# A change to a kernel

A Trainium2 kernel in Tile for eight cores. Each change is traced through the code before it is run; then its result is given, and at the end why.

## The inputs

From the reference program:

~~~python
D_MODEL = 1024
BATCH = 1
SEQ = 256
DEPTH = 1
DEC_BATCH = 1
DEC_SEQ = 2048
PAST_LEN = 256
GRID_W = 64
CONV_DIM = 512
CONV_WIDTH = 31
N_HEADS = 8
QK_NOPE = 64
QK_ROPE = 32
V_DIM = 64
Q_LORA = 256
KV_LORA = 128
N_EXPERTS = 16
EXPERT_FF = 512
EC_FACTOR = 2
ROPE_BASE = 10000.0
Q_BLOCK = 128
EPS = 1e-6
IN_SIZES = (2 * CONV_DIM, Q_LORA, KV_LORA, QK_ROPE, 2 * D_MODEL)
IN_COLS = sum(IN_SIZES)
IN_SPLITS = tuple(int(s) for s in np.cumsum(IN_SIZES)[:-1])
kernel_name = 'hybrid_conformer_mla_ec_moe_diffusion_step'
~~~

The reference program's inputs, by name, type and shape, before any split over the cores:

~~~text
x_prompt: bfloat16 [1, 256, 1024]
x_sample: bfloat16 [1, 2048, 1024]
cache_ckv: bfloat16 [1, 1, 256, 128]
cache_kpe: bfloat16 [1, 1, 256, 32]
c: bfloat16 [1, 1024]
c_ctx: bfloat16 [1024]
w_ada: bfloat16 [1, 1024, 6144]
b_ada: bfloat16 [1, 6144]
norm1: bfloat16 [1, 1024]
w_in: bfloat16 [1, 1024, 3488]
conv_dw: bfloat16 [1, 31, 512]
conv_dw_b: bfloat16 [1, 512]
conv_ln_g: bfloat16 [1, 512]
conv_ln_b: bfloat16 [1, 512]
w_conv_out: bfloat16 [1, 512, 1024]
q_norm: bfloat16 [1, 256]
w_qb: bfloat16 [1, 256, 768]
kv_norm: bfloat16 [1, 128]
w_kvb: bfloat16 [1, 128, 1024]
w_o_mla: bfloat16 [1, 512, 1024]
w_out: bfloat16 [1, 1024, 1024]
norm2: bfloat16 [1, 1024]
w_router: bfloat16 [1, 1024, 16]
w_e_gate: bfloat16 [1, 16, 1024, 512]
w_e_up: bfloat16 [1, 16, 1024, 512]
w_e_down: bfloat16 [1, 16, 512, 1024]
final_norm: bfloat16 [1024]
~~~

## The kernel

This version passes the check below. Parts that the changes do not touch are left out, as marked.

~~~python
import numpy as np
import ml_dtypes
import concourse.bass as bass
from concourse.libnrt import PhysicalAddress
from concourse.replica_groups import get_dma_mask_from_physical, logical_to_physical_core_id
from concourse import mybir
F32 = mybir.dt.float32
F32R = mybir.dt.float32r
F16 = mybir.dt.float16
BF16 = mybir.dt.bfloat16
I32 = mybir.dt.int32
U32 = mybir.dt.uint32
AF = mybir.ActivationFunctionType
OP = mybir.AluOpType
AX = mybir.AxisListType
ALL = ("core_a", "core_b", "hbm")
GROUPS = [list(range(8))]
EPS = 1e-6
def input_shard_spec():
    return {
        "w_ada": (None, None, ALL),
        "b_ada": (None, ALL),
        "w_qb": (None, None, ALL),
        "w_kvb": (None, None, ALL),
        "w_e_gate": (None, ALL, None, None),
        "w_e_up": (None, ALL, None, None),
        "w_e_down": (None, ALL, None, None),
    }
def _tables():
    n, half = 2048, 16
    rows = n // 64
    r = np.repeat(np.arange(rows), 64).astype(np.float32)
    c = np.tile(np.arange(64), rows).astype(np.float32)
    fr = (10000.0 ** (-np.arange(0, half, 2, dtype=np.float32) / half)).astype(np.float32)
    ar, ac = r[:, None] * fr, c[:, None] * fr
    cos = np.concatenate([np.cos(ar), np.cos(ar), np.cos(ac), np.cos(ac)], 1).astype(np.float32)
    sin = np.concatenate([-np.sin(ar), np.sin(ar), -np.sin(ac), np.sin(ac)], 1).astype(np.float32)
    tok = np.concatenate([cos, sin], 1)
    return tok, np.ascontiguousarray(tok.T)
def kernel(tc, ins, outs, dbg=None):
    nc = tc.nc
    P = 128
# ... lines 43 to 66 left out
    NR = 4
# ... lines 68 to 71 left out
    caps = np.tile(np.array([256.0, 32.0], np.float32), (128, 1))
# ... lines 73 to 87 left out
    with es:
        const = es.enter_context(tc.tile_pool(name="const", bufs=1))
        dram = es.enter_context(tc.tile_pool(name="dram", bufs=1, space=bass.MemoryType.DRAM))
        ps = es.enter_context(tc.tile_pool(name="ps", bufs=4, space=bass.MemoryType.PSUM))
        wk = es.enter_context(tc.tile_pool(name="wk", bufs=2))
        arena = es.enter_context(tc.tile_pool(name="arena", bufs=1))
        def A(shape, dt, off, name):
            return arena.tile(shape, dt, name=name, offset=off)
        R2, R3, R4, R5, R6, R7, R8, R9, R10 = 55808, 88064, 103936, 112128, 122304, 135456, 144672, 149792, 157984
        def mmt(shape=None, dt=F32):
            return ps.tile(shape or [P, 512], dt, tag="mm", bufs=4, name="mmt")
        def dump(name, ap, eng=None):
            if dbg is not None and name in dbg:
                (eng or nc.sync).dma_start(dbg[name], ap)
        V, S, G, T = nc.vector, nc.scalar, nc.gpsimd, nc.tensor
        id32 = const.tile([P, P], F32, name="id32")
        id16 = const.tile([P, P], F16, name="id16")
        idbf = const.tile([P, P], BF16, name="idbf")
        vrows = const.tile([64, P], BF16, name="vrows")
# ... lines 107 to 114 left out
        nc.sync.dma_start(vrows[8:16, :], ins["c_ctx"][:].rearrange("(k p) -> k p", p=P))
        nc.scalar.dma_start(idbf[:], c_idbf[:, :])
        nc.sync.dma_start(vrows[16:24, :], ins["norm1"][0, :].rearrange("(k p) -> k p", p=P))
        nc.scalar.dma_start(vrows[24:30, :], ins["b_ada"][0, :].rearrange("(k p) -> k p", p=P))
# ... lines 119 to 122 left out
        dwr = const.tile([31, 512], BF16, name="dwr")
# ... lines 124 to 134 left out
        nc.sync.dma_start(id32[:], c_id32[:, :])
        nc.sync.dma_start(id16[:], c_id16[:, :])
        nc.sync.dma_start(winA[:, :, 1024:1440], wisrc[:, :, 1024:1440])
        qkg = const.tile([P, 384], BF16, name="qkg")
        nc.sync.dma_start(qkg[:, 0:256], ins["q_norm"][0:1, :].broadcast_to([P, 256]))
        nc.sync.dma_start(qkg[:, 256:384], ins["kv_norm"][0:1, :].broadcast_to([P, 128]))
        rtok = const.tile([P, 3, 64], F32, name="rtok")
# ... lines 142 to 144 left out
        mask = const.tile([P, 2], F32, name="mask")
        nc.sync.dma_start(mask[:], c_msk[bass.ds(pid, 1), :, :].rearrange("o p t -> (o p) t"))
        wkv = const.tile([P, 128], BF16, name="wkv")
        nc.sync.dma_start(wkv[:], ins["w_kvb"][0])
        wqr = const.tile([P, 2, 96], BF16, name="wqr")
        nc.sync.dma_start(wqr[:], ins["w_qb"][0].rearrange("(k p) c -> p k c", p=P))
        cck = const.tile([P, 2, 128], BF16, name="cck")
        nc.sync.dma_start(cck[:], ins["cache_ckv"][0, 0].rearrange("(a p) f -> p a f", p=P))
        ckp = const.tile([P, 2, 32], BF16, name="ckp")
# ... lines 154 to 157 left out
        nc.sync.dma_start(rfeat[64:128, :], c_feat[:, :])
        wco = A([P, 4, 1024], BF16, R4, "wco")
        for q4 in range(4):
            c0 = 1440 + q4 * 512
# ... lines 162 to 164 left out
        partS = dram.tile([2048, 1024], BF16, name="partS")
        partP = dram.tile([256, 1024], BF16, name="partP")
        zt = const.tile([P, 512], BF16, name="zt")
# ... lines 168 to 170 left out
        onesh = const.tile([P, P], F16, name="onesh")
        V.memset(onesh[:], 1.0 / 512)
        onesb = const.tile([P, P], BF16, name="onesb")
        V.memset(onesb[:], 1.0 / 512)
        epst = const.tile([P, 1], F32, name="epst")
        V.memset(epst[:], EPS)
        negh = const.tile([P, 4], F32, name="negh")
        V.memset(negh[:], -0.5)
        pv = mmt([P, 512], BF16)
        T.transpose(pv[:, 0:64], vrows[:], idbf[0:64, 0:64])
        vc = const.tile([P, 64], F32, name="vc")
        V.tensor_copy(vc[:], pv[:, 0:64])
        sg = wk.tile([P, 16], F32, name="sg")
        S.activation(sg[:], vc[:, 0:16], AF.Tanh, scale=0.5)
        sl = wk.tile([P, 16], F32, name="sl")
        V.scalar_tensor_tensor(sl[:], sg[:], 1.0, vc[:, 0:16], OP.add, OP.mult)
        V.tensor_scalar(sl[:], sl[:], 0.5, None, OP.mult)
        st = const.tile([P, 8, 4], F16, name="st")
# ... lines 189 to 195 left out
        mtmp = wk.tile([P, 6, 4], F32, name="mtmp")
        V.tensor_copy(mtmp[:].rearrange("p a b -> p (a b)"), pm[:, 0:24])
        mloc = const.tile([P, 6, 2], F32, name="mloc")
        V.tensor_tensor(mloc[:], mtmp[:, :, 0:2], mtmp[:, :, 2:4], OP.add)
        V.tensor_tensor(mloc[:], mloc[:], vc[:, 24:30].unsqueeze(2).to_broadcast([P, 6, 2]), OP.add)
        mall = const.tile([P, 8, 12], F32, name="mall")
        with tc.collective(replica_groups=GROUPS, shared_outs=[mall[:]], sems=1) as cc:
            (recv,) = cc.sems
            inc = cc.remote_dma_broadcast_einops(mall[:], mloc[:].rearrange("p a b -> p (a b)"), remote_sem=recv, repeat="R p f -> S p R f")
            cc.wait_inc(recv, inc, acquire=[mall[:]])
        ss = const.tile([P, 4], F32, name="ss")
        V.memset(ss[:], 1.0)
        rs = const.tile([P, 4], F32, name="rs")
        xT = A([P, 8, 348], F32, R2 + 18432, "xT")
        xs = [None] * 3
        for t in (1, 0, 2):
            n = 128 if t < 2 else 92
            junk = wk.tile([P, 1024], BF16, name="junk", bufs=1)
            S.activation(junk[0:n, :], xt[0:n, t, :], AF.Square, accum_out=ss[0:n, t:t + 1])
        G.tensor_scalar(rs[:], ss[:], 1.0 / 1024, EPS, OP.mult, OP.add)
        G.tensor_tensor(rs[:], rs[:], negh[:], OP.pow)
# ... lines 217 to 220 left out
        for k in range(8):
            px = mmt()
            for t in range(3):
                n = 128 if t < 2 else 92
                T.transpose(px[:, t * 128:t * 128 + n], xs[t][0:n, k * 128:(k + 1) * 128], id32[0:n, 0:n])
            (S.copy if k % 2 else V.tensor_copy)(xT[:, k, :], px[:, 0:348])
        mv = mall[:].rearrange("p r (j w) -> p (r j) w", w=2)
        a1 = const.tile([P, 8, 2], F32, name="a1")
# ... lines 229 to 232 left out
        for k in range(8):
            htmp = wk.tile([P, 288], F32, name="htmp")
            for (a, b, w) in ((0, 62, 1), (62, 348, 0)):
                V.tensor_scalar(hh[:, k, a:b], xT[:, k, a:b], a1[:, k, w:w + 1], sh1[:, k, w:w + 1], OP.mult, OP.add)
            for (a, b, w) in ((30, 62, 1), (62, 318, 0)):
                S.activation(htmp[:, a - 30:b - 30], xT[:, k, a:b], AF.Identity, bias=sh1[:, k, w:w + 1], scale=a1[:, k, w:w + 1])
            G.tensor_tensor(hl[:, k, :], htmp[:], hh[:, k, 30:318], OP.subtract)
        for (a, m) in ((0, 0), (15, 1), (318, 0), (333, 1)):
# ... lines 241 to 243 left out
        TT = ((0, 32), (32, 128), (160, 128))
        kvout = const.tile([32, 160], BF16, name="kvout")
        qs = const.tile([P, 6], F32, name="qs")
        V.memset(qs[:], 1.0)
        qr = const.tile([P, 6], F32, name="qr")
        pqs = [ps.tile([P, 512], F32, tag=tg, bufs=2, name="pq") for tg in ("o", "o", "st")]
        for t, (o, n) in enumerate(TT):
            for k in range(8):
                T.matmul(pqs[t][0:n, 0:416], hh[:, k, 30 + o:30 + o + n], winA[:, k, 1024:1440], start=(k == 0), stop=False)
        qkvs = []
        for t, (o, n) in enumerate(TT):
            pq = pqs[t]
            for k in range(8):
                T.matmul(pq[0:n, 0:416], hl[:, k, o:o + n], winA[:, k, 1024:1440], start=False, stop=(k == 7))
            qkv = A([P, 416], F32, R2 + 6144 + t * 1664, f"qkv{t}")
            V.tensor_copy(qkv[0:n, :], pq[0:n, 0:416])
            junk = wk.tile([P, 1024], BF16, name="junk", bufs=1)
            S.activation(junk[0:n, 0:256], pq[0:n, 0:256], AF.Square, accum_out=qs[0:n, 2 * t:2 * t + 1])
            S.activation(junk[0:n, 256:384], pq[0:n, 256:384], AF.Square, accum_out=qs[0:n, 2 * t + 1:2 * t + 2], scale=float(2 ** 0.5))
            qkvs.append(qkv)
        for t, (o, n) in enumerate(TT):
            c = slice(2 * t, 2 * t + 2)
            G.tensor_scalar(qr[:, c], qs[:, c], 1.0 / 256, EPS, OP.mult, OP.add)
            G.tensor_tensor(qr[:, c], qr[:, c], negh[:, 0:2], OP.pow)
# ... lines 268 to 273 left out
            ksw = wk.tile([P, 32], F32, name="ksw")
# ... lines 275 to 288 left out
            pt3 = pt[:, 0:384].rearrange("p (b c) -> p b c", b=3)[:, :, 0:n]
            S.copy(snd[:, 0:3, o:o + n], pt3)
            S.copy(snd[64:96, 6, o:o + n], pt[0:32, 384:384 + n])
            V.tensor_tensor(snd[:, 3:6, o:o + n], pt3, snd[:, 0:3, o:o + n], OP.subtract)
            V.tensor_tensor(snd[96:128, 6, o:o + n], pt[0:32, 384:384 + n], snd[64:96, 6, o:o + n], OP.subtract)
        gat = A([P, 8, 7, 288], F16, R2, "gat")
        kvd = dram.tile([32, 8, 160], BF16, name="kvd")
# ... lines 296 to 302 left out
        for ch in range(4):
            T.transpose(pdw[:, ch * 32:ch * 32 + 31], dwr[:, ch * 128:(ch + 1) * 128], idbf[0:31, 0:31])
        dwT = const.tile([P, 4, 32], BF16, name="dwT")
        V.tensor_scalar(dwT[:, :, 0:31], pdw[:, 0:128].rearrange("p (a b) -> p a b", a=4)[:, :, 0:31], 0.5, None, OP.mult)
        hgb = const.tile([P, 8], F32, name="hgb")
        V.tensor_scalar(hgb[:], vc[:, 34:42], 0.5, None, OP.mult)
        diags = []
        for ch in range(4):
            dg = A([P, 31, 128], BF16, (R3, R3 + 7936, R7, R3)[ch], f"diag{ch}")
            diags.append(dg)
            G.tensor_tensor(dg[:], idbf[:].unsqueeze(1).to_broadcast([P, 31, 128]), dwT[:, ch, 0:31].unsqueeze(2).to_broadcast([P, 31, 128]), OP.mult)
        vt = A([P, 4, 348], F16, R6, "vt")
        cv = A([P, 4, 288], F32, R6 + 2784, "cv")
        cvh = A([P, 4, 288], F16, R6 + 9696, "cvh")
        for ch in range(4):
            pb = mmt()
            for k in range(8):
                T.matmul(pb[:, 0:348], winA[:, k, 512 + ch * 128:640 + ch * 128], hh[:, k, :], start=(k == 0), stop=(k == 7))
            sgb = wk.tile([P, 348], F32, name="sgb", bufs=1)
            S.activation(sgb[:], pb[:, 0:348], AF.Tanh, scale=0.5)
            pa = mmt()
            for k in range(8):
# ... lines 325 to 327 left out
        def conv_taps():
            for ch in range(4):
                pc = ps.tile([P, 512], F32, tag="o", bufs=2, name="pc")
                for tap in range(31):
                    T.matmul(pc[:, 0:318], diags[ch][:, tap, :], vt[:, ch, tap:tap + 318], start=(tap == 0), stop=(tap == 30))
                    if tap % 4 == 3:
                        yield
                S.activation(cv[:, ch, 0:32], pc[:, 0:32], AF.Identity, bias=vc[:, 30 + ch:31 + ch])
                S.activation(cv[:, ch, 32:288], pc[:, 62:318], AF.Identity, bias=vc[:, 30 + ch:31 + ch])
                V.tensor_copy(cvh[:, ch, :], cv[:, ch, :])
                yield
        cs = A([P, 4, 288], F16, R6 + 9696, "cs")
        def conv_norm():
            pmu = mmt()
            for ch in range(4):
                T.matmul(pmu[:, 0:288], onesh[:], cvh[:, ch, :], start=(ch == 0), stop=(ch == 3))
            sqb = A([P, 4, 288], BF16, R6 + 7392, "sqb")
            V.tensor_tensor(cv[:], cv[:], pmu[:, 0:288].unsqueeze(1).to_broadcast([P, 4, 288]), OP.subtract)
            S.activation(sqb[:], cv[:], AF.Square)
            yield
            yield
            pva = mmt()
            for ch in range(4):
                T.matmul(pva[:, 0:288], onesb[:], sqb[:, ch, :], start=(ch == 0), stop=(ch == 3))
            lr = A([P, 288], F32, R6 + 12000, "lr")
            S.activation(lr[:], pva[:, 0:288], AF.Sqrt, bias=epst[:, 0:1])
            V.reciprocal(lr[:], lr[:])
            V.tensor_tensor(cv[:], cv[:], lr[:].unsqueeze(1).to_broadcast([P, 4, 288]), OP.mult)
# ... lines 356 to 362 left out
        mrow = const.tile([P, 2, 48], F32, name="mrow")
        V.tensor_copy(mrow[:], mv.rearrange("p g w -> p w g"))
        t2 = wk.tile([P, 2, 8], F32, name="t2")
# ... lines 366 to 371 left out
        mr = const.tile([96, P], F32, name="mr")
        V.tensor_copy(mr[:], pr[0:96, 0:128])
        mr16 = const.tile([96, P], F16, name="mr16")
        V.tensor_copy(mr16[:], pr[0:96, 0:128])
        mdram = dram.tile([2, 48, P], F32, name="mdram")
        nc.sync.dma_start(mdram[:].rearrange("w g p -> (w g) p"), mr[:])
        mdram16 = dram.tile([2, 48, P], F16, name="mdram16")
        nc.sync.dma_start(mdram16[:].rearrange("w g p -> (w g) p"), mr16[:])
        wq = const.tile([P, 2, 128], BF16, name="wq")
# ... lines 381 to 383 left out
        KA = A([97, 2560], F32R, 0, "KA")
        QA = A([97, 2304], F32R, 10240, "QA")
        ckT = A([P, 256], BF16, 19456, "ckT")
        ckP = A([P, 2, 8, 32], F16, 19968, "ckP")
        VA = A([P, 20, 128], F16, R8, "VA")
# ... lines 389 to 391 left out
        id32r = const.tile([P, P], F32R, name="id32r")
        V.tensor_copy(id32r[:], id32[:])
        one1 = const.tile([P, 1], F32, name="one1")
        V.memset(one1[:], 1.0)
        pck = mmt([P, 1024], BF16)
        for a in range(2):
            T.transpose(pck[:, a * 128:(a + 1) * 128], cck[:, a, :], idbf[:])
            T.transpose(pck[0:32, 256 + a * 128:384 + a * 128], ckp[:, a, :], idbf[:])
        V.tensor_copy(ckT[:], pck[:, 0:256])
        S.copy(KA[64:96, 0:256], pck[0:32, 256:512])
        pk = mmt()
        T.matmul(pk[0:64, 0:256], wkv[:, 0:64], ckT[:], start=True, stop=True)
        S.copy(KA[0:64, 0:256], pk[0:64, 0:256])
        for h in range(2):
            G.tensor_copy(ckP[:, h, :, :], gat[:, :, 2 + 3 * h, 0:32])
        def cpr(h, a=0, n=256):
            return ckP[:, h, :, :].rearrange("p a b -> p (a b)")[:, a:a + n]
        QS = QA[:, 0:2048].rearrange("p (b r t) -> p r b t", b=4, r=8)
        def build_k(m):
# ... lines 411 to 421 left out
            for h in range(2):
                T.matmul(pk[0:64, 0:n], wkv[:, 0:64], srcs[h], start=(h == 0), stop=(h == 1))
            S.copy(KA[0:64, c0:c0 + n], pk[0:64, 0:n])
            V.tensor_tensor(dpe, pe_[0], pe_[1], OP.add)
        def build_q(m):
# ... lines 427 to 434 left out
            if m < 4:
                for r in range(2):
                    (S.copy if r else V.tensor_copy)(QS[0:64, 2 * m + r, :, :], pq[0:64, r * 256:r * 256 + 256].rearrange("p (b t) -> p b t", b=4))
                qm = wk.tile([P, 512], F32, name="qm", bufs=1)
                V.tensor_tensor(qm[64:128, :], pq[64:128, :], rfeat[64:128, m * 512:m * 512 + 512], OP.mult)
# ... lines 440 to 442 left out
            else:
                S.copy(QA[0:96, 2048:2304], pq[0:96, 0:256])
        def build_v(g):
            pvv = mmt()
            cnt = 8 if g < 2 else 4
            for i in range(cnt):
# ... lines 449 to 451 left out
                elif ch < 18:
                    r, hf = (ch - 2) // 2, (ch - 2) % 2
                    lhs = gat[:, r, 2, 32 + hf * 128:160 + hf * 128]
                else:
                    lhs = cpr(0, (ch - 18) * 128, 128)
                T.matmul(pvv[:, i * 64:(i + 1) * 64], lhs, wkv[:, 64:128], start=True, stop=True)
            V.tensor_copy(VA[:, g * 8:g * 8 + cnt, 0:64], pvv[:, 0:cnt * 64].rearrange("p (a b) -> p a b", a=cnt))
        cg = A([P, 8, 288], F16, R7, "cg")
        ga = A([P, 8, 288], F16, R7 + 4608, "ga")
        def gate(j):
            pg = mmt()
            for k in range(8):
                T.matmul(pg[:, 0:288], winG[:, k, j * 128:128 + j * 128], hh[:, k, 30:318], start=(k == 0), stop=(k == 7))
            S.activation((cg if j < 8 else ga)[:, j % 8, :], pg[:, 0:288], AF.Tanh, scale=0.5)
        def wco_unit(j):
            pg = mmt()
            for k in range(4):
                T.matmul(pg[:, 0:288], wco[:, k, j * 128:(j + 1) * 128], cs[:, k, :], start=(k == 0), stop=(k == 3))
            V.scalar_tensor_tensor(cg[:, j, :], cg[:, j, :], 1.0, pg[:, 0:288], OP.add, OP.mult)
# ... lines 471 to 483 left out
        def gates():
            for j in range(16):
                gate(j)
                yield
        def wcos():
            for j in range(8):
                wco_unit(j)
                yield
        def chain(*gens):
            for g in gens:
                yield from g
        def merge(*streams):
            live = [[g, n, 0] for g, n in streams]
            while live:
                st_ = min(live, key=lambda z: z[2] / z[1])
                try:
                    next(st_[0])
                    st_[2] += 1
                except StopIteration:
                    live.remove(st_)
        def view(t_, a, t):
            o, n = TT[t]
            return t_[:, a * o:a * o + a * n].rearrange("p (a f) -> p a f", a=a)
        def pass1(b):
            tiles = range(16, 18) if b == 4 else range(4 * b, 4 * b + 4)
            keysets = [(2304, 256)] if b == 4 else [(i * 512, 512 if i < 4 else 256) for i in range(5)]
            for z in tiles:
                mx = wk.tile([P, 5], F32, name="mx", bufs=3)
                for i, (k0, n) in enumerate(keysets):
                    p1 = mmt()
                    T.matmul(p1[:, 0:n], QA[0:96, z * 128:z * 128 + 128], KA[0:96, k0:k0 + n], start=True, stop=True)
                    V.tensor_reduce(mx[:, i:i + 1], p1[:, 0:n], AX.X, OP.max)
                    yield
                V.tensor_reduce(Z[:, z, 96:97], mx[:, 0:len(keysets)], AX.X, OP.max, negate=True)
            n = 128 * len(tiles)
            pz = mmt()
            for i, z in enumerate(tiles):
                T.matmul(pz[0:97, i * 128:(i + 1) * 128], Z[:, z, :], id16[:], start=True, stop=True)
            S.copy(QA[96:97, b * 512:b * 512 + n], pz[96:97, 0:n])
            yield
        def pass2(b, odst):
            chunks = range(18, 20) if b == 4 else range(18)
            n = 256 if b == 4 else 512
            po = ps.tile([P, 512], F32, tag="o", bufs=2, name="po")
            pend = []
            def pv(last):
                ch, pe, first = pend.pop(0)
                T.matmul(po[:, 0:n], VA[:, ch, :], pe[:, 0:n], start=first, stop=last)
            for i, ch in enumerate(chunks):
                pS = ps.tile([P, 512], F32, tag="st", bufs=2, name="pS")
                T.matmul(pS[:, 0:n], KA[:, ch * 128:(ch + 1) * 128], QA[:, b * 512:b * 512 + n], start=True, stop=True)
                pe = wk.tile([P, 512], F16, name="pe", bufs=4)
                S.activation(pe[:, 0:n], pS[:, 0:n], AF.Exp)
                pend.append((ch, pe, i == 0))
                if len(pend) > 1:
                    pv(False)
                yield
            pv(True)
            yield
            epi.append(epilogue(b, n, po, odst))
        def epilogue(b, n, po, odst):
            nq = n // 128
            srow = wk.tile([65, 512], F32, name="srow", bufs=1)
            S.copy(srow[64:65, 0:n], po[64:65, 0:n])
            yield
            pr_ = mmt()
            for i in range(nq):
                T.matmul(pr_[:, i:i + 1], srow[64:65, i * 128:(i + 1) * 128], one1[64:65, 0:1], start=True, stop=True)
            rc4 = wk.tile([P, 4], F32, name="rc4")
            V.reciprocal(rc4[:, 0:nq], pr_[:, 0:nq])
            rrep = wk.tile([P, 4, 64], F32R, name="rrep", bufs=1)
# ... lines 555 to 557 left out
            for i in range(nq):
                T.matmul(pb_[0:64, i * 128:(i + 1) * 128], rrep[:, i, :], id32r[:], start=True, stop=True)
            rc = wk.tile([64, 512], F32, name="rc", bufs=1)
            S.copy(rc[:, 0:n], pb_[0:64, 0:n])
            V.tensor_tensor(odst, po[0:64, 0:n].rearrange("p (a b) -> p a b", a=8), rc[:, 0:n].rearrange("p (a b) -> p a b", a=8), OP.mult)
            yield
        def exchange_o(t):
            src, dst = view(osb, 8, t), view(oal, 8, t)
            with tc.collective(replica_groups=GROUPS, shared_outs=[dst], sems=1) as cc:
                (s0,) = cc.sems
                inc = cc.remote_dma_broadcast_einops(dst, src, remote_sem=s0, rearrange="R p S f -> S p R f")
                cc.wait_inc(s0, inc, acquire=[dst])
        def tail(t):
            o, n = TT[t]
            w = 1 if t == 0 else 0
            o8, o4 = view(oal, 8, t), view(oap, 4, t)
# ... lines 574 to 576 left out
            for g in range(2):
# ... lines 578 to 581 left out
                aog = wk.tile([P, 4, 128], F32, name="aog", bufs=1)
# ... lines 583 to 587 left out
            junk = wk.tile([P, 1024], BF16, name="junk", bufs=1)
            for hf in range(2):
                po = mmt()
                for k in range(8):
                    T.matmul(po[0:n, :], mix[:, k, o:o + n], wout[:, k, hf * 512:(hf + 1) * 512], start=(k == 0), stop=(k == 7))
                c = slice(hf * 512, (hf + 1) * 512)
                V.tensor_tensor(x2[0:n, t, c], po[0:n, :], rowv["g1", w][0:n, c], OP.mult)
                V.tensor_tensor(x2[0:n, t, c], x2[0:n, t, c], xm[0:n, t, c], OP.add)
                S.activation(junk[0:n, c], x2[0:n, t, c], AF.Square, accum_out=s2[0:n, 2 * t + hf:2 * t + hf + 1])
                yield
            V.tensor_tensor(r2[0:n, t:t + 1], s2[0:n, 2 * t:2 * t + 1], s2[0:n, 2 * t + 1:2 * t + 2], OP.add)
# ... lines 599 to 601 left out
            for g in (0, 1):
                ph = mmt()
                for b in range(4):
                    T.transpose(ph[:, b * 128:b * 128 + n], x2[0:n, t, (g * 4 + b) * 128:(g * 4 + b + 1) * 128], id32[0:n, 0:n])
                p3 = ph[:].rearrange("p (b c) -> p b c", b=4)[:, :, 0:n]
                S.copy(x2T[:, g * 4:g * 4 + 4, 0:n], p3)
                yield
            h2 = A([P, 1024], F32, 47616, f"h2_{t}")
            h2b = wk.tile([P, 1024], BF16, name="h2b", tag="b2k")
            for hf in range(2):
                c = slice(hf * 512, (hf + 1) * 512)
                V.scalar_tensor_tensor(h2[0:n, c], x2[0:n, t, c], r2[0:n, t:t + 1], rowv["A2", w][0:n, c], OP.mult, OP.mult)
                if hf == 0:
                    pl = mmt()
                    for k in range(8):
                        T.matmul(pl[0:n, 0:16], x2T[:, k, 0:n], wrA[:, w, k, :], start=(k == 0), stop=(k == 7))
                    yield
                V.tensor_tensor(h2b[0:n, c], h2[0:n, c], rowv["B2", w][0:n, c], OP.add)
            lg = wk.tile([P, 16], F32, name="lg")
            V.scalar_tensor_tensor(lg[0:n, :], pl[0:n, 0:16], r2[0:n, t:t + 1], cstT[0:n, w * 16:w * 16 + 16], OP.mult, OP.add)
            nc.sync.dma_start(h2d_in[t][:, :], h2b[0:n, :])
            yield
            nm = wk.tile([P, 2], F32, name="nm")
            V.tensor_reduce(nm[0:n, 0:1], lg[0:n, :], AX.X, OP.max, negate=True)
            ex = wk.tile([P, 16], F32, name="ex")
            S.activation(ex[0:n, :], lg[0:n, :], AF.Exp, bias=nm[0:n, 0:1], accum_out=nm[0:n, 1:2])
            V.reciprocal(nm[0:n, 1:2], nm[0:n, 1:2])
            V.tensor_scalar(ex[0:n, :], ex[0:n, :], nm[0:n, 1:2], None, OP.mult)
            ex3 = wk.tile([P, 16, 3], BF16, name="ex3")
            for i in range(3):
                V.tensor_copy(ex3[0:n, :, i], ex[0:n, :])
                if i < 2:
                    V.tensor_tensor(ex[0:n, :], ex[0:n, :], ex3[0:n, :, i], OP.subtract)
            yield
            yield
            pt = mmt([P, 1024], BF16)
            T.transpose(pt[0:48, 0:n], ex3[0:n, :, :].rearrange("p a b -> p (a b)"), idbf[0:n, 0:n])
            V.tensor_copy(affT[:, o:o + n], pt[0:48, 0:n])
            yield
        def gather_h2(t):
            n = TT[t][1]
            dst = h2dP[:]
            with tc.collective(replica_groups=GROUPS, shared_outs=[dst], sems=1) as cc:
                (s0,) = cc.sems
                inc = cc.remote_dma_broadcast_einops(dst, h2d_in[t][:, :], remote_sem=s0, repeat="R t d -> S (R t) d")
                cc.wait_inc(s0, inc, acquire=[dst])
        def ov(t, b):
            return view(osb, 8, t) if t == 0 else view(osb, 8, t)[:, :, (b % 2) * 64:(b % 2) * 64 + 64]
        def run(g):
            for _ in g:
                pass
        def rest(t):
            yield from tail(t)
            if t == 0:
                gather_h2(t)
            yield
        taps = conv_taps()
        for _ in range(17):
            next(taps)
        merge((taps, 17), (kvq(), 13))
        lp = es.enter_context(tc.tile_pool(name="lp", bufs=1))
# ... lines 663 to 669 left out
        wr = lp.tile([P, 8, 16], BF16, name="wr")
        nc.sync.dma_start(wr[:], ins["w_router"][0].rearrange("(k p) c -> p k c", p=P))
        wr32 = lp.tile([P, 8, 16], F32, name="wr32")
        G.tensor_copy(wr32[:], wr[:])
        wrA = lp.tile([P, 2, 8, 16], F32, name="wrA")
# ... lines 675 to 679 left out
        crow = lp.tile([1, 160], F32, name="crow")
        V.memset(crow[:, 32:160], 1.0)
        V.tensor_copy(crow[:, 0:32], pcs[0:1, 0:32])
        pcs2 = mmt()
        T.matmul(pcs2[:, 0:32], crow[:, 32:160], crow[:, 0:32], start=True, stop=True)
        cstT = lp.tile([P, 32], F32, name="cstT")
        V.tensor_copy(cstT[:], pcs2[:, 0:32])
        rowv = {}
        for (nm, g0, dt, off) in (("g1", 16, F16, R3 + 8192), ("A2", 32, F32, R9), ("B2", 24, F32, R3), ("g2", 40, F16, R9 + 8192)):
            for w in range(2):
                sz = 4096 if dt == F32 else 2048
                rt_ = A([P, 1024], dt, off + w * sz, f"{nm}{w}")
                rowv[nm, w] = rt_
                src = (mdram if dt == F32 else mdram16)[w:w + 1, g0:g0 + 8, :].rearrange("w g p -> w (g p)")
                nc.sync.dma_start(rt_[:], src.broadcast_to([P, 1024]))
        triT = lp.tile([P, 384], BF16, name="triT")
        nc.sync.dma_start(triT[:], c_tri[:, :])
        selT = lp.tile([P, 256], F32, name="selT")
        nc.sync.dma_start(selT[:], c_sel[:, :])
        bselT = lp.tile([6, 130], BF16, name="bselT")
        nc.sync.dma_start(bselT[:], c_bsel[:, :])
        pstT = lp.tile([P, NR], I32, name="pstT")
        nc.sync.dma_start(pstT[:], c_pst[:, :])
        capT = lp.tile([P, 2], F32, name="capT")
        nc.sync.dma_start(capT[:], c_caps[:, :])
        payT = lp.tile([P, 18, 2, 4], F16, name="payT")
        payS = lp.tile([P, 18, 2], F16, name="payS")
# ... lines 707 to 709 left out
        iot = lp.tile([P, 256], F16, name="iot")
        G.iota(iot[:], [[1, 256]], base=0, channel_multiplier=0, allow_small_or_imprecise_dtypes=True)
        Z = A([P, 18, 97], F16, R3 + 12288, "Z")
        G.memset(Z[:], 0.0)
        p1s = chain(pass1(4), pass1(0), pass1(1), pass1(2), pass1(3))
        def take(g, n):
            for _ in range(n):
                try:
                    next(g)
                except StopIteration:
                    return
                yield
        merge((chain(conv_norm(), gates(), wcos()), 29), (take(p1s, 36), 36))
        we = []
        def load_w(e, which):
            off = ((23040, 31232, 39424), (47616, 0, 8192))[e][which]
            nm = ("w_e_gate", "w_e_up", "w_e_down")[which]
            t_ = A([P, 8, 512] if which < 2 else [P, 4, 1024], BF16, off, f"we{e}{which}")
            if e == 1:
                G.tensor_copy(t_[0:6, 0, 0:1], af[:, 0, 0:1])
            nc.sync.dma_start(t_[:], ins[nm][0, e].rearrange("(k p) c -> p k c", p=P))
            return t_
        we.append([load_w(0, i) for i in range(3)])
        fnb = A([P, 1024], BF16, R4 + 28672, "fnb")
        nc.sync.dma_start(fnb[:], ins["final_norm"][:].unsqueeze(0).broadcast_to([P, 1024]))
        osb = A([64, 8 * 288], F16, R4 + 12288, "osb")
        oal = A([64, 8 * 288], F16, R4 + 16896, "oal")
        oap = A([P, 4 * 288], F16, R4 + 21504, "oap")
        mix = A([P, 8, 288], F16, R4 + 23808, "mix")
        x2 = A([P, 3, 1024], F32, R4, "x2")
        s2 = lp.tile([P, 6], F32, name="s2")
        V.memset(s2[:], 1.0)
        r2 = lp.tile([P, 4], F32, name="r2")
        h2d_in = [dram.tile([n, 1024], BF16, name=f"h2d_in{t}") for t, (o, n) in enumerate(TT)]
        h2dS = dram.tile([2048, 1024], BF16, name="h2dS")
        h2dP = dram.tile([256, 1024], BF16, name="h2dP")
        affT = lp.tile([48, 288], BF16, name="affT")
        epi = []
        def flush():
            yield
            while epi:
                yield from epi.pop(0)
        def ex_o(t):
            yield from flush()
            exchange_o(t)
            yield
# ... lines 756 to 758 left out
        merge((pass2(2, ov(2, 2)), 19), (take(p1s, 99), 10), (chain(ex_o(1), rest(0)), 25))
        merge((pass2(3, ov(2, 3)), 19), (chain(flush(), rest(1)), 22))
        run(ex_o(2))
        run(tail(2))
        nc.sync.dma_start(outs[2][0, 0].rearrange("(r t) f -> t r f", r=8), kvd[:, :, 0:128])
        nc.sync.dma_start(outs[3][0, 0].rearrange("(r t) f -> t r f", r=8), kvd[:, :, 128:160])
        dump("x2", x2[:])
        af = A([6, 8, 288], BF16, R7 + 4608, "af")
        with tc.collective(replica_groups=GROUPS, shared_outs=[af[:], h2dS[0:1024, :], h2dS[1024:2048, :]], sems=3) as cc:
            i0 = cc.remote_dma_broadcast_einops(af[:], affT[:], remote_sem=cc.sems[0], rearrange="R (S a) f -> S a R f")
            cc.wait_inc(cc.sems[0], i0, acquire=[af[:]])
            for t in (1, 2):
                dst = h2dS[(t - 1) * 1024:t * 1024, :]
                i1 = cc.remote_dma_broadcast_einops(dst, h2d_in[t][:, :], remote_sem=cc.sems[t], repeat="R t d -> S (R t) d")
                cc.wait_inc(cc.sems[t], i1, acquire=[dst])
        ye = [None] * 3
        ye[0] = A([P, 2, 1024], BF16, 16384, "ye0")
        we.append([load_w(1, i) for i in range(3)])
        afb = A([P, 8, 288], F32, R2, "afb")
        afh = A([P, 8, 288], BF16, R7, "afh")
        for r in range(8):
            pb = mmt()
            T.matmul(pb[:, 0:288], bselT[:, 0:128], af[:, r, :], start=True, stop=True)
            V.tensor_copy(afh[:, r, :], pb[:, 0:288].bitcast(BF16).rearrange("p (f two) -> p f two", two=2)[:, :, 1])
            S.copy(afb[:, r, :], pb[:, 0:288])
        pk = mmt()
        afp = lp.tile([6, 256], BF16, name="afp")
        G.tensor_copy(afp[:].rearrange("p (r t) -> p r t", r=8), af[:, :, 0:32])
        for ch in range(18):
            if ch < 16:
                src = af[:, ch // 2, 32 + (ch % 2) * 128:160 + (ch % 2) * 128]
            else:
                src = afp[:, (ch - 16) * 128:(ch - 15) * 128]
            T.matmul(pk[:, ch * 2:ch * 2 + 2], src, bselT[:, 128:130], start=True, stop=True)
        afk = lp.tile([P, 18, 2], F32, name="afk")
        V.tensor_copy(afk[:].rearrange("p a b -> p (a b)"), pk[:, 0:36])
        lo = lp.tile([P, 2], I32, name="lo")
        V.memset(lo[:], 0)
        cj = A([P, 8, 256], BF16, R2 + 25600, "cj")
        cjp = wk.tile([P, 8, 32], BF16, name="cjp", bufs=1)
        for i in range(NR):
            th = wk.tile([P, 2], I32, name="th")
            V.tensor_tensor(th[:], lo[:], pstT[:, i:i + 1].to_broadcast([P, 2]), OP.add)
            thf = th[:].bitcast(F32)
            cnt = wk.tile([P, 2], F32, name="cnt")
            src = afh if i < 2 else afb
            G.tensor_scalar(cjp[:], src[:, :, 0:32], thf[:, 1:2], None, OP.is_ge)
            V.tensor_scalar(cj[:], src[:, :, 32:288], thf[:, 0:1], None, OP.is_ge, OP.add, accum_out=cnt[:, 0:1])
            V.tensor_reduce(cnt[:, 1:2], cjp[:].rearrange("p a b -> p (a b)"), AX.X, OP.add)
            se = wk.tile([P, 2], BF16, name="se")
            V.tensor_tensor(se[:], cnt[:], capT[:], OP.is_ge)
            pn = mmt()
            T.matmul(pn[:, 0:2], triT[:, 256:384], se[:], start=True, stop=True)
            dl = wk.tile([P, 2], I32, name="dl")
            V.tensor_scalar(dl[:], pn[:, 0:2], float(1 << (24 - 6 * i)), None, OP.mult)
            V.tensor_tensor(lo[:], lo[:], dl[:], OP.add)
        pth = mmt()
        for e in range(2):
            T.matmul(pth[:, e * 2:e * 2 + 2], selT[:, e * 128:(e + 1) * 128], lo[:].bitcast(F32), start=True, stop=True)
        thr = lp.tile([P, 2, 2], F32, name="thr")
        V.tensor_copy(thr[:].rearrange("p a b -> p (a b)"), pth[:, 0:4])
        mk = lp.tile([P, 18, 2], BF16, name="mk")
        V.tensor_tensor(mk[:, 0:16, :], afk[:, 0:16, :], thr[:, :, 0].unsqueeze(1).to_broadcast([P, 16, 2]), OP.is_ge)
        V.tensor_tensor(mk[:, 16:18, :], afk[:, 16:18, :], thr[:, :, 1].unsqueeze(1).to_broadcast([P, 2, 2]), OP.is_ge)
        exc = lp.tile([P, 18, 2], BF16, name="exc")
        V.memset(exc[:], 0.0)
        ca = wk.tile([P, 16, 2], F32, name="ca")
        V.tensor_copy(ca[:], mk[:, 0:16, :])
        for sft in (1, 2, 4, 8):
            cb = wk.tile([P, 16, 2], F32, name="cb")
# ... lines 829 to 833 left out
        pp = mmt()
        T.matmul(pp[:, 0:36], triT[:, 0:128], mk[:].rearrange("p a b -> p (a b)"), start=True, stop=False)
        T.matmul(pp[:, 0:36], triT[:, 128:256], exc[:].rearrange("p a b -> p (a b)"), start=False, stop=True)
        pos = lp.tile([P, 18, 2], F32, name="pos")
        pf = pos[:].rearrange("p a b -> p (a b)")
# ... lines 839 to 843 left out
        ix = lp.tile([P, 6, 4], F32, name="ix")
        V.memset(ix[:], 0.0)
        idx = lp.tile([P, 6], I32, name="idx")
        val = lp.tile([P, 6], F32, name="val")
        for e in range(2):
            pidx = mmt()
            oh = A([P, 16, 256], F16, R2 + 9216 + e * 8192, f"oh{e}")
            ohp = lp.tile([P, 2, 32], F16, name="ohp", tag=f"ohp{e}")
            for ch in range(16):
                V.tensor_scalar(oh[:, ch, :], iot[:], pos[:, ch, e:e + 1], None, OP.is_equal)
            for ch in range(2):
                V.tensor_scalar(ohp[:, ch, :], iot[:, 0:32], pos[:, 16 + ch, e:e + 1], None, OP.is_equal)
            for hf in range(2):
                for ch in range(16):
                    T.matmul(pidx[:, hf * 4:hf * 4 + 4], oh[:, ch, hf * 128:(hf + 1) * 128], payT[:, ch, e, :], start=(ch == 0), stop=(ch == 15))
            for ch in range(2):
                T.matmul(pidx[0:32, 8:12], ohp[:, ch, :], payT[:, 16 + ch, e, :], start=(ch == 0), stop=(ch == 1))
            V.tensor_copy(ix[:, 3 * e:3 * e + 2, :].rearrange("p a b -> p (a b)"), pidx[:, 0:8])
            V.tensor_copy(ix[0:32, 3 * e + 2, :], pidx[0:32, 8:12])
            c = slice(3 * e, 3 * e + 3)
            V.scalar_tensor_tensor(idx[:, c], ix[:, c, 0], 64.0, ix[:, c, 1], OP.mult, OP.add)
            V.tensor_tensor(val[:, c], ix[:, c, 2], ix[:, c, 3], OP.add)
        for e in range(2):
            wg_, wu_, wd_ = we[e]
            xgT = A([P, 8, 288], BF16, R7 + e * 4608, f"xgT{e}")
            groups = [(3 * e + 2, 32, 256), (3 * e, 128, 0), (3 * e + 1, 128, 128)]
            for (g, n, c0) in groups:
                xg = A([P, 1024], BF16, R4 + 12288 + g * 2048, f"xg{g}")
                nc.gpsimd.indirect_dma_start(out=xg[0:n, :], out_offset=None, in_=(h2dP if n == 32 else h2dS)[:], in_offset=bass.IndirectOffsetOnAxis(ap=idx[0:n, g:g + 1].bitcast(U32), axis=0))
                for hb in range(2):
                    px = mmt([P, 1024], BF16)
                    for b in range(4):
                        T.transpose(px[:, b * 128:b * 128 + n], xg[0:n, (hb * 4 + b) * 128:(hb * 4 + b + 1) * 128], idbf[0:n, 0:n])
                    p3 = px[:, 0:512].rearrange("p (b c) -> p b c", b=4)[:, :, 0:n]
                    (V.tensor_copy if hb else S.copy)(xgT[:, hb * 4:hb * 4 + 4, c0:c0 + n], p3)
            ac = A([P, 4, 288], BF16, R8 + e * 2304, f"ac{e}")
            for j in range(4):
                pg = mmt()
                pu = mmt()
                for k in range(8):
                    T.matmul(pg[:, 0:288], wg_[:, k, j * 128:(j + 1) * 128], xgT[:, k, :], start=(k == 0), stop=(k == 7))
                for k in range(8):
                    T.matmul(pu[:, 0:288], wu_[:, k, j * 128:(j + 1) * 128], xgT[:, k, :], start=(k == 0), stop=(k == 7))
                sl_ = wk.tile([P, 288], F32, name="sl_")
                S.activation(sl_[:], pg[:, 0:288], AF.Silu)
                V.tensor_tensor(ac[:, j, :], sl_[:], pu[:, 0:288], OP.mult)
                if j == 0:
                    ye[1 + e] = A([P, 8, 1024], BF16, (R2, 23040)[e], f"ye{1 + e}")
            for (g, n, c0) in groups:
                ysb = A([P, 1024], BF16, R3 + 512 + g * 2048, f"ysb{g}")
                for hf in range(2):
                    py = mmt()
                    for k in range(4):
                        T.matmul(py[0:n, :], ac[:, k, c0:c0 + n], wd_[:, k, hf * 512:(hf + 1) * 512], start=(k == 0), stop=(k == 3))
                    if hf:
                        V.tensor_scalar(ysb[0:n, 512:1024], py[0:n, :], val[0:n, g:g + 1], None, OP.mult)
                    else:
                        S.activation(ysb[0:n, 0:512], py[0:n, :], AF.Copy, scale=val[0:n, g:g + 1])
                nc.gpsimd.indirect_dma_start(out=(partP if n == 32 else partS)[:], out_offset=bass.IndirectOffsetOnAxis(ap=idx[0:n, g:g + 1].bitcast(U32), axis=0), in_=ysb[0:n, :], in_offset=None, compute_op=(OP.add if e == 1 else OP.bypass))
        s3 = lp.tile([P, 6], F32, name="s3")
        ORD = (1, 2, 0)
        recv = [A([P, 8, 1024], BF16, (39424, R2 + 16384, 0)[t], f"recv{t}") for t in range(3)]
        nn = [TT[t][1] for t in range(3)]
        shared = [recv[t][0:nn[t]] for t in ORD] + [ye[t][:] for t in ORD]
        with tc.collective(replica_groups=GROUPS, shared_outs=shared, sems=6) as cc:
            inc = [None] * 6
            for t in ORD:
                src = partP[:] if t == 0 else partS[(t - 1) * 1024:t * 1024, :]
                inc[t] = cc.remote_dma_broadcast_einops(recv[t][0:nn[t]], src, remote_sem=cc.sems[t], rearrange="R (S t) d -> S t R d")
            for t in ORD:
                o, n = TT[t]
                w = 1 if t == 0 else 0
                cc.wait_inc(cc.sems[t], inc[t], acquire=[recv[t][0:n]])
                tm = A([P, 1024], F32, (R3, R9, R9 + 4096)[t], f"tm{t}")
                yo = ye[t][:, 0, :]
                junk = wk.tile([P, 1024], BF16, name="junk", bufs=1)
                for hf in range(2):
                    c = slice(hf * 512, (hf + 1) * 512)
                    pc = mmt()
                    for r in range(8):
                        T.matmul(pc[0:n, :], idbf[0:n, 0:n], recv[t][0:n, r, c], start=(r == 0), stop=(r == 7))
                    V.tensor_tensor(tm[0:n, c], pc[0:n, :], rowv["g2", w][0:n, c], OP.mult)
                    V.tensor_tensor(tm[0:n, c], tm[0:n, c], x2[0:n, t, c], OP.add)
                    S.activation(junk[0:n, c], tm[0:n, c], AF.Square, accum_out=s3[0:n, 2 * t + hf:2 * t + hf + 1])
                rr = wk.tile([P, 1], F32, name="rr")
                V.tensor_tensor(rr[0:n, :], s3[0:n, 2 * t:2 * t + 1], s3[0:n, 2 * t + 1:2 * t + 2], OP.add)
                S.activation(rr[0:n, :], rr[0:n, :], AF.Sqrt, scale=1.0 / 1024, bias=epst[0:n, 0:1])
                V.reciprocal(rr[0:n, :], rr[0:n, :])
                V.tensor_tensor(tm[0:n, 0:512], tm[0:n, 0:512], fnb[0:n, 0:512], OP.mult)
                S.activation(yo[0:n, 0:512], tm[0:n, 0:512], AF.Copy, scale=rr[0:n, 0:1])
                V.scalar_tensor_tensor(yo[0:n, 512:1024], tm[0:n, 512:1024], rr[0:n, 0:1], fnb[0:n, 512:1024], OP.mult, OP.mult)
                for arm in tc.SwitchCoreId([mybir.EngineType.Pool], n=128):
                    me = arm.logical % 8
                    root = arm.logical - me
                    root_phys = logical_to_physical_core_id(root, arm.node_id_4)
                    if me:
                        pa = PhysicalAddress.from_phys(root_phys, node_id=arm.node_id_4)
                        yd = ye[0][32 * (me % 4):32 * (me % 4) + 32, me // 4, :] if t == 0 else ye[t][:, me, :]
                        cc.remote_dma(yd, yo[0:n, :], remote_sem=cc.sems[3 + t], pid=pa.pnc, routing_id=pa.rid, dma_engine_mask=get_dma_mask_from_physical(int(arm) % 128, root_phys))
                    else:
                        total = sum(bin(get_dma_mask_from_physical(logical_to_physical_core_id(root + r, arm.node_id_4), root_phys)).count("1") for r in range(1, 8))
                        cc.wait_inc(cc.sems[3 + t], total, acquire=[ye[t][:]])
            with tc.If(pid_sp == 0):
                for t in ORD:
                    if t == 0:
                        nc.sync.dma_start(outs[0][0].rearrange("(a p) d -> p a d", a=2), ye[0][:])
                    else:
                        dst = outs[1][0].rearrange("(r t) d -> t r d", r=8)[(t - 1) * 128:t * 128]
                        nc.sync.dma_start(dst[:, 0:4], ye[t][:, 0:4])
                        nc.sync.dma_start(dst[:, 4:8], ye[t][:, 4:8])
~~~

## The check

Each version is built for the chip and then run in the instruction-level simulator with its race detector on. The run must end, and the outputs must be finite and agree with the reference within bounds. A version can fail by a data race, a semaphore race, a deadlock, NaN or inf, wrong values, a read of memory that it has not written, or a refusal by the build. The simulator fills memory that was never written with NaN and refuses most reads of bytes that still belong to an earlier tile. Tile gives a tile its slot at its first write; tiles of one tag take their slots in the order in which the code first writes them, while other ready work may be reordered; a deadlock over slots is found when the kernel is built.

## Change 1, to the kernel above

~~~diff
--- before.py
+++ after.py
@@ -638,6 +638,10 @@
             T.transpose(pt[0:48, 0:n], ex3[0:n, :, :].rearrange("p a b -> p (a b)"), idbf[0:n, 0:n])
             V.tensor_copy(affT[:, o:o + n], pt[0:48, 0:n])
             yield
+        def keep_warm(n):
+            pw = mmt()
+            for _ in range(n):
+                T.matmul(pw[:], id16[:], rowv["g2", 0][:, 0:512], start=True, stop=True)
         def gather_h2(t):
             n = TT[t][1]
             dst = h2dP[:]
@@ -776,6 +780,10 @@
         we.append([load_w(1, i) for i in range(3)])
         afb = A([P, 8, 288], F32, R2, "afb")
         afh = A([P, 8, 288], BF16, R7, "afh")
+        x2r = A([P, 3, 1024], F32R, R6, "x2r")
+        for t in range(3):
+            n = TT[t][1]
+            S.copy(x2r[0:n, t, :], x2[0:n, t, :])
         for r in range(8):
             pb = mmt()
             T.matmul(pb[:, 0:288], bselT[:, 0:128], af[:, r, :], start=True, stop=True)
@@ -863,6 +871,7 @@
             c = slice(3 * e, 3 * e + 3)
             V.scalar_tensor_tensor(idx[:, c], ix[:, c, 0], 64.0, ix[:, c, 1], OP.mult, OP.add)
             V.tensor_tensor(val[:, c], ix[:, c, 2], ix[:, c, 3], OP.add)
+        keep_warm(24)
         for e in range(2):
             wg_, wu_, wd_ = we[e]
             xgT = A([P, 8, 288], BF16, R7 + e * 4608, f"xgT{e}")
@@ -895,11 +904,13 @@
                     py = mmt()
                     for k in range(4):
                         T.matmul(py[0:n, :], ac[:, k, c0:c0 + n], wd_[:, k, hf * 512:(hf + 1) * 512], start=(k == 0), stop=(k == 3))
-                    if hf:
-                        V.tensor_scalar(ysb[0:n, 512:1024], py[0:n, :], val[0:n, g:g + 1], None, OP.mult)
-                    else:
-                        S.activation(ysb[0:n, 0:512], py[0:n, :], AF.Copy, scale=val[0:n, g:g + 1])
+                    c = slice(hf * 512, (hf + 1) * 512)
+                    V.scalar_tensor_tensor(ysb[0:n, c], py[0:n, :], val[0:n, g:g + 1], rowv["g2", 1 if n == 32 else 0][0:n, c], OP.mult, OP.mult)
                 nc.gpsimd.indirect_dma_start(out=(partP if n == 32 else partS)[:], out_offset=bass.IndirectOffsetOnAxis(ap=idx[0:n, g:g + 1].bitcast(U32), axis=0), in_=ysb[0:n, :], in_offset=None, compute_op=(OP.add if e == 1 else OP.bypass))
+        sqd = lp.tile([1, 1], F32, name="sqd")
+        S.activation(sqd[:], ac[0:1, 3, 0:1], AF.Square)
+        S.activation(sqd[:], sqd[:], AF.Sqrt, bias=epst[0:1, 0:1])
+        keep_warm(44)
         s3 = lp.tile([P, 6], F32, name="s3")
         ORD = (1, 2, 0)
         recv = [A([P, 8, 1024], BF16, (39424, R2 + 16384, 0)[t], f"recv{t}") for t in range(3)]
@@ -920,18 +931,17 @@
                 for hf in range(2):
                     c = slice(hf * 512, (hf + 1) * 512)
                     pc = mmt()
+                    T.matmul(pc[0:n, :], id32r[0:n, 0:n], x2r[0:n, t, c], start=True, stop=False)
                     for r in range(8):
-                        T.matmul(pc[0:n, :], idbf[0:n, 0:n], recv[t][0:n, r, c], start=(r == 0), stop=(r == 7))
-                    V.tensor_tensor(tm[0:n, c], pc[0:n, :], rowv["g2", w][0:n, c], OP.mult)
-                    V.tensor_tensor(tm[0:n, c], tm[0:n, c], x2[0:n, t, c], OP.add)
-                    S.activation(junk[0:n, c], tm[0:n, c], AF.Square, accum_out=s3[0:n, 2 * t + hf:2 * t + hf + 1])
+                        T.matmul(pc[0:n, :], idbf[0:n, 0:n], recv[t][0:n, r, c], start=False, stop=(r == 7))
+                    S.activation(junk[0:n, c], pc[0:n, :], AF.Square, accum_out=s3[0:n, 2 * t + hf:2 * t + hf + 1])
+                    V.tensor_tensor(tm[0:n, c], pc[0:n, :], fnb[0:n, c], OP.mult)
                 rr = wk.tile([P, 1], F32, name="rr")
                 V.tensor_tensor(rr[0:n, :], s3[0:n, 2 * t:2 * t + 1], s3[0:n, 2 * t + 1:2 * t + 2], OP.add)
                 S.activation(rr[0:n, :], rr[0:n, :], AF.Sqrt, scale=1.0 / 1024, bias=epst[0:n, 0:1])
                 V.reciprocal(rr[0:n, :], rr[0:n, :])
-                V.tensor_tensor(tm[0:n, 0:512], tm[0:n, 0:512], fnb[0:n, 0:512], OP.mult)
                 S.activation(yo[0:n, 0:512], tm[0:n, 0:512], AF.Copy, scale=rr[0:n, 0:1])
-                V.scalar_tensor_tensor(yo[0:n, 512:1024], tm[0:n, 512:1024], rr[0:n, 0:1], fnb[0:n, 512:1024], OP.mult, OP.mult)
+                V.tensor_scalar(yo[0:n, 512:1024], tm[0:n, 512:1024], rr[0:n, 0:1], None, OP.mult)
                 for arm in tc.SwitchCoreId([mybir.EngineType.Pool], n=128):
                     me = arm.logical % 8
                     root = arm.logical - me
~~~

### Trace

1. The hunks, in order.
 - `keep_warm(n)`: one `mmt()` tile (tag "mm", 4 slots, one bank) and n matmuls of `id16` by `rowv["g2", 0][:, 0:512]`.
 - `x2r`: a new arena tile [128, 3, 1024] F32R at offset R6, filled by three `S.copy` from `x2`.
 - `keep_warm(24)` goes before the expert loop.
 - `ysb`: both halves now come from one VectorE `scalar_tensor_tensor`, by `val` and by `rowv["g2", ...]`.
 - `sqd` in pool lp, two activations, then `keep_warm(44)`.
 - Final loop: an `id32r` by `x2r` matmul opens each PSUM group, the g2 multiply and x2 add go away, and `fnb` is multiplied straight from `pc`.

2. `keep_warm`. Shapes: the stationary operand is `id16` [128,128] F16 and the moving operand is [128,512] F16. The output is [128,512] F32, which is 2048 bytes, exactly one bank as the Trainium skill's PSUM page allows. Could its operand be unwritten? `rowv["g2", 0]` is filled on all 128 partitions by `nc.sync.dma_start(rt_[:], src.broadcast_to([P, 1024]))`, and `id16` by its own DMA. Nothing reads `pw`, and every matmul has start and stop set on the same engine. Its slot is released after the last matmul, so later `mmt()` tiles can follow. No fault here.

3. `ysb`. One input is PSUM (`py`), one is SBUF (g2, F16) and the scalar is `val`, F32 [n,1], all from partition 0. The PSUM page allows at most one tensor input from PSUM, and this has one. The row choice is `1 if n == 32 else 0`. The n=32 group goes to `partP`, read back at t=0 where `w = 1`, and the n=128 groups go to `partS`, read at t=1,2 with w=0. g2 depends only on column and w, so multiplying before the sum over experts and cores gives the same value up to bf16 rounding. The algebra holds.

4. `sqd`. `ac[0:1, 3, 0:1]` uses the `ac` left by e=1, written at j=3 by `V.tensor_tensor(ac[:, j, :], ...)`. The second activation reads what the first wrote; Tile supplies the semaphore. `epst` is set early by memset. Legal.

5. Final arithmetic. `pc` now holds x2 plus the sum of eight g2-scaled parts. The squares feed `s3`, `tm` is `pc * fnb`, and both halves of `yo` are multiplied by `rr`. This equals the former x·fnb·rr. The group opens with start=True on the `x2r` matmul and the following nine accumulate or close, so the has_written rule is met. `id32r` is written by `V.tensor_copy(id32r[:], id32[:])`. F32R on both operands of that matmul matches `rrep` with `id32r` in `epilogue`. The ScalarE and VectorE reads of `pc` share a bank, but Tile serializes same-bank pairs within a tensor.

6. Where does `x2r` lie? R6 = 122304. Size per partition is 3·1024·4 = 12288, so it covers [122304, 134592). R7 = 135456 lies above it, so `afh` and `af` are clear. The tiles named from R6 were:
 - `vt`: [122304, 125088)
 - `cv`, from 125088
 - `cs`: [132000, 134304)
 - `lr`: [134304, 135456)
 
 All of those serve the convolution, which is over by the printed `wcos()`. From R6 names alone the region looks free.

7. But do tiles based on R4 reach across R6? R4 = 103936, and the span R4 to R6 is only 18368 bytes. Adding them up:
 - `x2`: [103936, 116224), clear of `x2r`
 - `osb`, R4+12288: [116224, 120832), clear
 - `oal`, R4+16896: [120832, 125440), overlaps
 - `oap`, R4+21504: [125440, 127744), overlaps
 - `mix`, R4+23808: [127744, 132352), overlaps
 - `fnb`, R4+28672: [132608, 134656), overlaps in [132608, 134592)
 - `xg{g}`, R4+12288+2048g: g=2 is [120320, 122368), overlapping 64 bytes; g=3, 4, 5 are [122368, 128512), wholly inside

8. `oal`, `oap` and `mix`: their printed users end with `tail(2)`, for example `mix[:, k, o:o + n]` in the out projection. `run(tail(2))` is written before `x2r`, so those slots can be released first. They do not block.

9. `fnb`: written by `nc.sync.dma_start(fnb[:], ins["final_norm"]...)` before the attention merges, thus before `x2r` in code order. Its readers are in the final loop, `V.tensor_tensor(tm[0:n, c], pc[0:n, :], fnb[0:n, c], OP.mult)`, for t = 1, 2, 0. So `fnb` is live until the very end. Arena tiles share bytes by offset, and a later tile takes its bytes at its first write, after the release of the earlier ones. The first `S.copy(x2r[0:n, t, :], ...)` therefore waits on the release of `fnb`.

10. Does that wait ever end? The release of `fnb` needs the multiply by `fnb`, which reads `pc`. `pc` is opened by `T.matmul(pc[0:n, :], id32r[0:n, 0:n], x2r[0:n, t, c], start=True, stop=False)`, which reads `x2r`, which needs the `S.copy`. The chain is: `x2r` first write → `fnb` release → `tm` multiply → `pc` matmul → `x2r` write. It closes on itself for every t, and no order of ready work opens it.

11. A second cycle, even with `fnb` set aside: `xg2`, the first group at e=0, overlaps `x2r` in [122304, 122368). Its gather would wait for the release of `x2r`, whose last reader is the final loop's matmul. That group also needs `recv[t]`, sent from `partS`/`partP`, which come from the scatters, which come from `ysb`, which needs `xg`. The same holds for g=3 to 5. This is also a circular wait.

12. Could it instead turn up as corrupt `fnb` values or a read of another tile's bytes? That would require `x2r` to take the bytes while `fnb` is still due to be read, and slot assignment waits for release. Running out of space does not apply either, since the offsets are inside the region already in use.

13. Weighing: steps 2 to 5 show arithmetic and operands in order. The certain fault is the placement of `x2r` at R6, under the live `fnb` and the coming `xg` tiles. The `fnb` cycle is met first, at the first `S.copy`, on every schedule, and the `xg` cycle stands behind it. The forecast is that the slot waits form a cycle which the build reports as a deadlock.

Verdict before the run: it deadlocks (chance of passing: 3 in 100).

### Result

The version deadlocked.

~~~text
concourse.bass_interp.DeadlockException: Deadlock detected!
Tile x2r_2436 (needed by I-2437, InstTensorCopy from kernel.py::786) is waiting for a slot of tag 'offset=122304 bytes=12288 bufs=1 align_bytes=32' of pool 'arena' (bufs=1); live tiles on the bytes of that tag's free slots: fnb_1386.
Tile recv2_3150 (needed by I-3151, InstRemoteDMABroadcastHostgenTriggerAnt from kernel.py::919) is waiting for a slot of tag 'offset=0 bytes=16384 bufs=1 align_bytes=32' of pool 'arena' (bufs=1); live tiles on the bytes of that tag's free slots: we11_2428, we12_2431.
Tile recv0_3148 (needed by I-3151, InstRemoteDMABroadcastHostgenTriggerAnt from kernel.py::919) is waiting for a slot of tag 'offset=39424 bytes=16384 bufs=1 align_bytes=32' of pool 'arena' (bufs=1); live tiles on the bytes of that tag's free slots: we02_1384, we10_2425.
Tile ye2_2987 (needed by I-3151, InstRemoteDMABroadcastHostgenTriggerAnt from kernel.py::919) is waiting for a slot of tag 'offset=23040 bytes=16384 bufs=1 align_bytes=32' of pool 'arena' (bufs=1); live tiles on the bytes of that tag's free slots: we00_1380, we01_1382.
If tiles on the same bytes must be live at the same time, give one of them other bytes, for example with offset= or a larger ring window.
Core 0, ins I-2737, InstDMACopy from kernel.py::881 deadlocked waiting for instruction I-2437, InstTensorCopy from kernel.py::786 to start in instruction I-2737
Core 0, ins I-2739, InstMatmult from kernel.py::885 deadlocked waiting for instruction I-2737, InstDMACopy from kernel.py::881 to complete in instruction I-2739
Core 0, ins I-2740, InstMatmult from kernel.py::885 deadlocked waiting for instruction I-2737, InstDMACopy from kernel.py::881 to complete in instruction I-2740
Core 0, ins I-2740, InstMatmult from kernel.py::885 deadlocked waiting for instruction I-2739, InstMatmult from kernel.py::885 to start in instruction I-2740
[cut]
~~~

## Trying a fix

Steps 9 and 10 found it: `x2r_2436`, 12288 bytes at 122304, waits for `fnb_1386`. Step 11's `xg` overlap is real too. The repair needs bytes clear of both: three 4096-byte pieces, at R4 + 24576 and under `tm1` and `tm2`, which move onto the finished `x2`.

~~~diff
--- before.py
+++ after.py
@@ -781,8 +781,8 @@
         afb = A([P, 8, 288], F32, R2, "afb")
         afh = A([P, 8, 288], BF16, R7, "afh")
-        x2r = A([P, 3, 1024], F32R, R6, "x2r")
+        x2r = [A([P, 1024], F32R, (R4 + 24576, R9, R9 + 4096)[t], f"x2r{t}") for t in range(3)]
         for t in range(3):
             n = TT[t][1]
-            S.copy(x2r[0:n, t, :], x2[0:n, t, :])
+            S.copy(x2r[t][0:n, :], x2[0:n, t, :])
         for r in range(8):
             pb = mmt()
@@ -926,5 +926,5 @@
                 w = 1 if t == 0 else 0
                 cc.wait_inc(cc.sems[t], inc[t], acquire=[recv[t][0:n]])
-                tm = A([P, 1024], F32, (R3, R9, R9 + 4096)[t], f"tm{t}")
+                tm = A([P, 1024], F32, (R3, R4, R4 + 4096)[t], f"tm{t}")
                 yo = ye[t][:, 0, :]
                 junk = wk.tile([P, 1024], BF16, name="junk", bufs=1)
@@ -932,5 +932,5 @@
                     c = slice(hf * 512, (hf + 1) * 512)
                     pc = mmt()
-                    T.matmul(pc[0:n, :], id32r[0:n, 0:n], x2r[0:n, t, c], start=True, stop=False)
+                    T.matmul(pc[0:n, :], id32r[0:n, 0:n], x2r[t][0:n, c], start=True, stop=False)
                     for r in range(8):
                         T.matmul(pc[0:n, :], idbf[0:n, 0:n], recv[t][0:n, r, c], start=False, stop=(r == 7))
~~~

The first piece fills [128512, 132608), between `xg5` and `fnb`; the others fill [149792, 157984), where the `A2` rows end with `tail(2)`, below `g2`. The last reads of `x2` are the three copies, so `tm1` and `tm2` may take [103936, 112128) without a cycle. A left-out arena tile on those bytes, or a numerical fault in the new F32R sum that the deadlock hid, remains possible; both look unlikely. Chance of passing: 87 in 100.

The patched version passed the check.

The run confirms the four edits together: every x2 row keeps its F32R copy, and the changed sum stays within bounds. It was not run on a chip. The patch cures the fault, since each piece of `x2r` now has bytes of its own until the final matmul. It gives up no part of the change; `tm1` and `tm2` now wait for the copies out of `x2`. The run did not test the `xg` overlap alone.

## Why change 1 failed

An arena tile takes its bytes at its first write, after the last use of the earlier tiles on them, so a new tile may not feed the last reader of a tile beneath it. The printed offsets and Tile's slot rule decide this. Before the change the final loop read `x2` in place, at [103936, 116224), and no printed tile first written after `fnb` reached its bytes.

On a chip. The build stops while the instructions are being ordered, so no program exists and nothing reaches a chip.

The trace in hindsight. The forecast was right. Steps 9 and 10 decided it, and the run settles step 12's doubt: the slot waits and no bytes are taken early. Step 11's overlaps follow from the printed offsets (`xg2` shares 64 bytes, `xg3` to `xg5` lie inside), but its link through `recv[t]` leaves out a part: the matmul that reads `x2r` opens the group and itself reads no `recv`. The order of tag "mm" puts it behind the gathers: `pc` is first written after the `px` tiles, whose transposes read `xg`. The link through `recv` holds by way of the slots: there are six `pc` tiles and four slots, so the last two wait for earlier groups that read `recv[1]`. As a separate deadlock this second cycle was not run; the patched version does not have it, since no piece of `x2r` shares bytes with an `xg` tile. Step 8 rested partly on left-out lines of `tail`; the message lists only `fnb` as live on those bytes, which agrees. Step 6's list of the tiles named from R6 leaves out `cvh` and `sqb`, which also serve only the convolution, so that omission does not matter. Step 5 miscounts: eight matmuls follow the opening one, nine in all, and the group is still opened and closed correctly.

To carry over. When a change adds a tile at a fixed arena offset, add up its byte span against every tile still to be read or still to be written there, and ask whether the last use of an overlapped earlier tile depends on the new one, and whether the last use of the new one depends on a tile still to be written there.
